# A change to a kernel

A Trainium2 kernel in Tile. Each change is traced through the code before it is run; then its result is given, and at the end why.

## The inputs

From the reference program:

~~~python
D_MODEL = 1024
BATCH = 1
SEQ = 1024
DEPTH = 1
HYENA_WIDTH = D_MODEL // 2
ATTN_WIDTH = D_MODEL - HYENA_WIDTH
ATTN_HEAD_DIM = 64
ATTN_HEADS = ATTN_WIDTH // (2 * ATTN_HEAD_DIM)
IN_WIDTH = 3 * HYENA_WIDTH + 3 * ATTN_WIDTH
FILTER_EMB_DIM = 33
FILTER_ORDER = 64
FILTER_TARGET = 1e-2
FILTER_FAST_DECAY_PCT = 0.3
FILTER_SLOW_DECAY_PCT = 1.5
D_FF = 4 * D_MODEL
ROPE_THETA = 10000.0
Q_BLOCK = 128
NORM_EPS = 1e-6
SUBLN_EPS = 1e-5
kernel_name = 'hybrid_hyena_diffattn_encoder_block'
F32 = jnp.float32
_first_inputs = setup_inputs
_narrow_inputs = setup_inputs
~~~

The reference program's inputs, by name, type and shape:

~~~text
x: float32 [1, 1024, 1024]
attn_pre_gain: float32 [1, 1024]
attn_post_gain: float32 [1, 1024]
w_in: float32 [1, 1024, 3072]
conv_w: float32 [1, 3, 1536]
conv_b: float32 [1, 1536]
filt_w1: float32 [1, 33, 64]
filt_b1: float32 [1, 64]
filt_w2: float32 [1, 64, 64]
filt_b2: float32 [1, 64]
filt_w3: float32 [1, 64, 64]
filt_b3: float32 [1, 64]
filt_w4: float32 [1, 64, 1024]
filt_freq: float32 [1, 64]
filt_bias: float32 [1, 512]
lam_q1: float32 [1, 64]
lam_k1: float32 [1, 64]
lam_q2: float32 [1, 64]
lam_k2: float32 [1, 64]
subln_gain: float32 [1, 128]
w_out: float32 [1, 1024, 1024]
mlp_pre_gain: float32 [1, 1024]
mlp_post_gain: float32 [1, 1024]
w_up: float32 [1, 1024, 4096]
w_down: float32 [1, 4096, 1024]
~~~

## The kernel

This version passes the check below. Parts that the changes do not touch are left out, as marked.

~~~python
import math
import concourse.bass as bass
import concourse.tile as tile
from concourse import mybir
from concourse.masks import make_identity
from concourse._compat import with_exitstack
F32 = mybir.dt.float32
F32R = mybir.dt.float32r
I32 = mybir.dt.int32
AF = mybir.ActivationFunctionType
ALU = mybir.AluOpType
AX = mybir.AxisListType
PSUM = bass.MemoryType.PSUM
P = 128
D = 1024
L = 1024
KT = D // P
# ... lines 18 to 20 left out
NF = 32
# ... lines 22 to 46 left out
LASTCUT = ((0, 512), (512, 256), (768, 256))
ET = mybir.EngineType
MAN = {ET.PE, ET.DVE, ET.Activation}
# ... lines 50 to 57 left out
def encoder_block(ctx, tc, a, out):
    nc = tc.nc
    mm = nc.tensor.matmul
    act = nc.scalar.activation
    V = nc.vector
    G = nc.gpsimd
    cp = ctx.enter_context(tc.tile_pool(name="cp", bufs=1))
    sm = ctx.enter_context(tc.tile_pool(name="sm", bufs=4))
# ... lines 66 to 69 left out
    def slot(tag, shape, dt, name):
        return S.tile(shape, dt, tag=tag, bufs=NBUF[tag], name=name)
    def bank(name, tag=None):
        if tag is None:
            tag = "ttox"[turn[0] % 4]
            turn[0] += 1
        return ps.tile([P, 512], F32, tag=tag, bufs=2 if tag == "t" else 1, name=name)
    def bank2(name):
        return ps.tile([P, 1024], F32, tag="b2", bufs=2, name=name)
# ... lines 79 to 84 left out
        V.tensor_scalar(out=r.bitcast(I32), in0=v.bitcast(I32), scalar1=-0.5, scalar2=1597463007.0,
                        op0=ALU.mult, op1=ALU.add)
        V.tensor_scalar(out=h, in0=v, scalar1=-0.5, scalar2=None, op0=ALU.mult)
        yield
        for _ in range(3):
# ... lines 90 to 96 left out
    def mean_rstd(ssq, n, name):
        v = sm.tile([P, n], F32, tag="rs_v", name=name + "_v")
        r = sm.tile([P, n], F32, tag="rs_r", name=name + "_r")
        t = sm.tile([P, n], F32, tag="rs_t", name=name + "_t")
        act(out=t, in_=ssq, func=AF.Sqrt, scale=1.0 / D, bias=eps_t)
        V.tensor_scalar(out=v, in0=ssq, scalar1=-0.5 / D, scalar2=-0.5 * EPS, op0=ALU.mult, op1=ALU.add)
        V.reciprocal(out=r, in_=t)
        if n == 1:
            V.scalar_tensor_tensor(out=t, in0=r, scalar=v, in1=r, op0=ALU.mult, op1=ALU.mult)
        else:
            V.tensor_tensor(out=t, in0=r, in1=r, op=ALU.mult)
            V.tensor_tensor(out=t, in0=t, in1=v, op=ALU.mult)
        V.scalar_tensor_tensor(out=r, in0=t, scalar=1.5, in1=r, op0=ALU.add, op1=ALU.mult)
        return r
    def rounded(eng, out, in_):
        if eng == "A":
            act(out=out, in_=in_, func=AF.Copy)
        else:
            (G if eng == "P" else V).tensor_copy(out=out, in_=in_)
    def less(eng, out, in_, hi):
        (G if eng == "P" else V).tensor_tensor(out=out, in0=in_, in1=f32(hi), op=ALU.subtract)
# ... lines 118 to 126 left out
    ov = out[0].rearrange("(p j) d -> j p d", j=8)
    xs = []
    def load_x(i):
        xt = slot("T", [P, D], F32, f"x{i}")
# ... lines 131 to 142 left out
        for n, nm in enumerate(("filt_b1", "filt_b2", "filt_b3", "filt_freq")):
# ... lines 144 to 152 left out
        V.tensor_copy(out=to, in_=colp[:, 0:n])
# ... lines 154 to 159 left out
    def col_raw(w, c, name, tag="W"):
        raw = slot(tag, [P, KT, P], F32, name + "_raw")
        nc.sync.dma_start(out=raw, in_=w.rearrange("(k p) n -> p k n", p=P)[:, :, c * P:(c + 1) * P])
        return raw
    def col_split(raw, name, tag="W"):
        return col_split_as(raw, name, tag, [P, KT, P])
    def col_split_as(raw, name, tag, shape, eng="P"):
        hi = slot(tag, shape, F32R, name + "_hi")
        act(out=hi, in_=raw, func=AF.Copy)
        lo = slot(tag, shape, F32R, name + "_lo")
# ... lines 170 to 175 left out
    def pair_raw(t, pr):
        c0 = 1536 + 512 * t + 256 * pr
        raws = []
        for kh in range(2):
            raw = slot("W", [P, 4, 256], F32, f"wq{t}{pr}{kh}_raw")
# ... lines 181 to 183 left out
    def pair_split(raws, t, pr, z):
        hi = slot("W", [P, KT, P], F32R, f"wq{t}{pr}{z}_hi")
        lo = slot("W", [P, KT, P], F32R, f"wq{t}{pr}{z}_lo")
# ... lines 187 to 191 left out
    def project_k(c, hf, k):
# ... lines 193 to 196 left out
        hi, lo = wcols[c]
# ... lines 198 to 216 left out
    def norm1_t(hf, k):
        tp = bank(f"n1t{hf}_{k}")
        for i in range(4):
            nc.tensor.transpose(out=tp[:, i * P:(i + 1) * P], in_=xn[4 * hf + i][:, k * P:(k + 1) * P], identity=ident)
        hi = slot("A", [P, 512], F32R, f"hT{k}_{hf}_0")
        lo = slot("A", [P, 512], F32R, f"hT{k}_{hf}_1")
        act(out=hi, in_=tp, func=AF.Identity, scale=pre_gain(k))
        V.scalar_tensor_tensor(out=lo, in0=tp, scalar=pre_gain(k), in1=f32(hi), op0=ALU.mult, op1=ALU.subtract)
        hT[k][0][hf], hT[k][1][hf] = hi, lo
    with tc.manual_schedule(engines=MAN | {ET.Pool}):
# ... lines 227 to 270 left out
    def short_conv(c, tag, name):
        pt = project(c)
# ... lines 273 to 286 left out
    SLOT = [((0, 2, 1, 3)[j % 4], j // 4) for j in range(8)]
# ... lines 288 to 291 left out
    ADD, SUB, MUL = ALU.add, ALU.subtract, ALU.mult
    def tt(eng, out, x, y, op):
        (G if eng == "P" else V).tensor_tensor(out=out, in0=x, in1=y, op=op)
# ... lines 295 to 298 left out
        nc.scalar.copy(out=t, in_=pt)
        return t
    def sum_diff(bank_of, j, name):
        hi = copied(bank_of(j + 4), f"c{name}{j}")
        lo = bank_of(j)
# ... lines 304 to 354 left out
        V.scalar_tensor_tensor(out=oo[:, 0, RE], in0=cr1[0], scalar=-1.0, in1=a1[:, RE], op0=MUL, op1=SUB)
# ... lines 356 to 364 left out
    def filter_mlp():
# ... lines 366 to 370 left out
        for g in range(2):
            lo = g * 64
# ... lines 373 to 392 left out
        V.tensor_tensor(out=wsd[:, 0, :], in0=w4[:, 0, :], in1=w4[:, 1, :], op=ALU.add)
        V.tensor_tensor(out=wsd[:, 1, :], in0=w4[:, 0, :], in1=w4[:, 1, :], op=ALU.subtract)
# ... lines 395 to 397 left out
        hs = [sm.tile([P, 512], F32R, tag="gr", bufs=2, name=f"h3{g}") for g in range(2)]
        hl = slot("B", [P, 512], F32R, "h3l")
        for g in range(2):
            own, other = slice(64 * g, 64 * g + 64), slice(64 - 64 * g, 128 - 64 * g)
            act(out=hs[g][own], in_=h[own], func=AF.Copy)
            V.tensor_tensor(out=hl[own], in0=h[own], in1=f32(hs[g][own]), op=ALU.subtract)
            G.dma_start(out=hs[g][other], in_=hl[own])
        return hs, ws
    def filter_spectrum(hf):
        dec = []
        for i in range(2):
            t = slot("T", [P, 4, 256], F32, f"dec{hf}_{i}")
            nc.sync.dma_start(out=t, in_=a["c_decay"][4 * i:4 * i + 4, :, hf * 256:hf * 256 + 256].rearrange("t p c -> p t c"))
            dec.append(t)
        fb = slot("T", [1, 256], F32, f"fb{hf}")
        nc.sync.dma_start(out=fb, in_=a["filt_bias"][:, hf * 256:hf * 256 + 256])
        hsd = [[slot("B", [P, 2, 2, 256], F32R, f"hsd{hf}_{j}_{s}") for s in range(2)] for j in range(4)]
        for i in range(8):
            g, n0 = i // 4, (i % 4) * P
            pt = bank(f"hsp{hf}_{i}")
            own = slice(64 * g, 64 * g + 64)
            ptv = pt.rearrange("p (s c) -> p s c", s=2)
            mm(out=ptv, lhsT=hs3[g][:, n0:n0 + P], rhs=ws4[0][:, :, hf * 256:hf * 256 + 256], start=True, stop=False)
            mm(out=ptv, lhsT=hs3[g][own, n0:n0 + P], rhs=ws4[1][own, :, hf * 256:hf * 256 + 256], start=False, stop=True)
            t = slot("T", [P, 2, 256], F32, f"hst{hf}_{i}")
            for s in range(2):
                V.tensor_tensor(out=t[:, s, :], in0=pt[:, s * 256:s * 256 + 256], in1=dec[i // 4][:, i % 4, :], op=ALU.mult)
            if i == 0:
                V.tensor_tensor(out=t[0:1, 0, :], in0=t[0:1, 0, :], in1=fb, op=ALU.add)
            j, rt = SLOT[i]
            act(out=hsd[j][0][:, rt], in_=t, func=AF.Copy)
            less(EHS[i % len(EHS)], hsd[j][1][:, rt], t, hsd[j][0][:, rt])
        nm = f"g{hf}"
        def product(cs):
            def of(j):
                pt = bank(f"{'bo'[cs]}{j}{nm}")
                for s in range(2):
                    dft(pt, 256 * s, j, (cs + s) % 2, lambda j, o: hsd[SLOT[j][0]][o][:, SLOT[j][1], s, :])
                return pt
# ... lines 437 to 443 left out
    def conv_unit(hf, uv):
        c0, nm = hf * 256, f"u{hf}"
        bk, cp_ = {}, {}
        def fetch(j, copy=None):
            pt = bk[j] = bank(f"b{j}{nm}")
            for cs in range(2):
                dft(pt, cs * 256, j, cs, lambda j, o: uv[SLOT[j][0]][o][:, SLOT[j][1], c0:c0 + 256])
            if copy:
                cp_[j] = sm.tile([P, 512], F32, tag="gr", bufs=2, name=f"{copy}{j}{nm}")
                nc.scalar.copy(out=cp_[j], in_=pt)
        def sum_diff_(j, name):
            t = pairs(f"sd{name}{j}")
            tt("V", t[:, 0, :], bk[j], cp_[j + 4], ADD)
# ... lines 457 to 460 left out
        def filters(kt):
            out = []
            for m in range(2):
                g = slot("T", [P, 2, 2, 256], F32, f"G{m}{nm}{kt}")
# ... lines 465 to 476 left out
        tt("V", ev1[:, 0, :], p2, p6, ADD)
# ... lines 478 to 486 left out
        for t, n, w, op in ((ex, 0, 0, ADD), (ex, 1, 0, SUB), (ey, 0, 1, SUB), (ey, 1, 1, ADD)):
# ... lines 488 to 493 left out
        tt("V", op_, oc, od, ADD)
# ... lines 495 to 501 left out
        tt("V", nx[:, 0, :], ex[:, 0, :], o0, ADD)
# ... lines 503 to 505 left out
        for o_, i_, c_, op in ((nx, RE, 0, SUB), (nx, IM, 1, ADD), (ex, RE, 0, ADD), (ex, IM, 1, SUB)):
            tt("V", o_[:, 1, i_], ex[:, 1, i_], cr0[c_], op)
# ... lines 508 to 511 left out
        V.scalar_tensor_tensor(out=oo[:, 0, RE], in0=cr1[0], scalar=-1.0, in1=a1[:, RE], op0=MUL, op1=SUB)
# ... lines 513 to 517 left out
        tt("V", oo[:, 1, IM], a1[:, IM], cr1[1], ADD)
        yield T256
        ny = pairs(f"ny{nm}")
        for o_, sgs in ((ny, (-HALF, HALF)), (ey, (HALF, -HALF))):
            for n, sg in enumerate(sgs):
                V.scalar_tensor_tensor(out=o_[:, n, :], in0=oo[:, n, :], scalar=sg, in1=ey[:, n, :], op0=MUL, op1=ADD)
                yield T512
        yield from unit_product(1, hf, (ny, ey), gs)
    def unit_product(kt, hf, X, gs):
        u = 2 * kt + hf
        nm = f"u{hf}{kt}"
        for m in range(2):
            g = gs[m]
            x = X[m].rearrange("p s (c n) -> p s c n", c=2)
            t2 = slot("T", [P, 2, 2, 256], F32, f"t2{m}{nm}")
            for c in range(2):
                V.tensor_tensor(out=t2[:, :, c, :], in0=x[:, :, 1 - c, :], in1=g[:, :, 1, :], op=ALU.mult)
                yield T512
            for c in range(2):
                V.tensor_tensor(out=x[:, :, c, :], in0=x[:, :, c, :], in1=g[:, :, 0, :], op=ALU.mult)
# ... lines 538 to 540 left out
            V.tensor_tensor(out=x[:, :, 1, :], in0=x[:, :, 1, :], in1=t2[:, :, 1, :], op=ALU.add)
            yield T512
        ab = slot("T", [P, 2, 512], F32, f"ab{nm}")
        df = slot("T", [P, 2, 512], F32, f"df{nm}")
        y0, y1, y2, y3 = (X[m][:, s] for m, s in ((0, 0), (1, 0), (1, 1), (0, 1)))
        V.tensor_tensor(out=ab[:, 0, :], in0=y0, in1=y1, op=ALU.add)
        yield T512
        V.tensor_tensor(out=ab[:, 1, :], in0=y2, in1=y3, op=ALU.add)
        yield T512
        V.tensor_tensor(out=df[:, 0, :], in0=y0, in1=y1, op=ALU.subtract)
        yield T512
        V.tensor_tensor(out=df[:, 1, 0:256], in0=y3[:, 256:512], in1=y2[:, 256:512], op=ALU.subtract)
        yield T256
        V.tensor_tensor(out=df[:, 1, 256:512], in0=y2[:, 0:256], in1=y3[:, 0:256], op=ALU.subtract)
        yield T256
        pq = [slot("T", [P, 2, 512], F32, f"pq{m}{nm}") for m in range(2)]
        for m, t in ((0, ab), (1, df)):
            V.tensor_tensor(out=pq[m][:, 0, :], in0=t[:, 0, :], in1=t[:, 1, :], op=ALU.add)
# ... lines 559 to 564 left out
    for step in ORDER:
# ... lines 566 to 571 left out
        else:
            convs[step] = short_conv(step, "U", f"sc{step}")
            if step >= 8:
                x1c = convs[step - 4]
                V.tensor_tensor(out=x1c, in0=x1c, in1=convs[step], op=ALU.mult)
                uvT.append(x1c)
    uv = [[slot("B", [P, 2, HW], F32R, f"uv{j}_{s}") for s in range(2)] for j in range(4)]
    def turn_uv():
        order = (4, 0, 6, 2, 5, 1, 7, 3)
        tps = {}
        def turn(j):
            tp = tps[j] = bank(f"uvt{j}")
            for c in range(4):
                nc.tensor.transpose(out=tp[:, c * P:(c + 1) * P], in_=uvT[c][:, j * P:(j + 1) * P], identity=ident)
            act(out=uv[SLOT[j][0]][0][:, SLOT[j][1], :], in_=tp, func=AF.Copy)
        turn(order[0])
        for n, j in enumerate(order):
            if n + 1 < 8:
                turn(order[n + 1])
            hi, lo = (uv[SLOT[j][0]][s][:, SLOT[j][1], :] for s in range(2))
            less("V", lo, tps[j], hi)
            yield T512
    qk_dram = [tc.dram_tile([NH, 2, 2, DH, L], F32, name=f"qk{t}") for t in range(2)]
    rope = [cp.tile([P, L], F32, tag=f"gb{i + 1}", name=f"rope{i}") for i in range(2)]
    for i in range(2):
        nc.sync.dma_start(out=rope[i], in_=a["c_rope"][i])
    def turned_by(t, out, pt, table):
        if t == 0:
            V.scalar_tensor_tensor(out=out, in0=pt, scalar=DH ** -0.5, in1=table, op0=MUL, op1=MUL)
        else:
            V.tensor_tensor(out=out, in0=pt, in1=table, op=MUL)
    x0_dram = [tc.dram_tile([P, L], F32, name=f"x0d{c}") for c in range(4)]
# ... lines 604 to 615 left out
    def stream(c, marks):
        for n in range(16):
            for fn in marks.get(n, ()):
# ... lines 619 to 622 left out
    def rotary_a(t, pr, pa):
        nm = f"{t}{pr}"
        ac, as_ = (slot("U", [P, L], F32, f"a{x}{nm}") for x in "cs")
# ... lines 626 to 629 left out
    def rotary_b(t, pr, pb, ac, as_):
        nm = f"{t}{pr}"
        bs, bc = (slot("U", [P, L], F32, f"b{x}{nm}") for x in "sc")
# ... lines 633 to 635 left out
        for z, (x_, y_, op) in enumerate(((ac, bs, SUB), (bc, as_, ADD))):
            tt("V", x_, x_, y_, op)
            hi, lo = y_.bitcast(F32R), x_.bitcast(F32R)
            act(out=hi, in_=x_, func=AF.Copy)
            tt("P", lo, x_, y_, SUB)
            for s_, half in enumerate((hi, lo)):
                nc.sync.dma_start(out=qk_dram[t][2 * pr:2 * pr + 2, :, s_, 32 * z:32 * z + 32, :].rearrange("h c j l -> (h c) j l"),
                                  in_=f32(half))
    with tc.manual_schedule(engines=MAN):
# ... lines 645 to 658 left out
        for n, (t, pr) in enumerate(todo):
# ... lines 660 to 665 left out
        for c in range(4):
            stream(c, {4: [lambda: x0_next(c + 1)]} if c < 3 else {})
            o = short_conv(c, "U", f"x0_{c}")
# ... lines 669 to 673 left out
    def v_weights(pr):
        ws = []
        for kh in range(2):
            nm = f"wv{pr}{kh}"
            raw = slot("B", [P, 4, 256], F32, nm + "_raw")
            nc.sync.dma_start(out=raw, in_=a["w_in"][0].rearrange("(k p) n -> p k n", p=P)[:, 4 * kh:4 * kh + 4, 2560 + pr * 256:2816 + pr * 256])
            ws.append(col_split_as(raw, nm, "B", [P, 4, 256], ELV[pr]))
        return ws
    def v_tile(pr, ws, i, pt, col):
        hf, q0 = i // 4, (i % 4) * P
        n = 0
        for k in range(KT):
            for (s, o) in ((0, 0), (1, 0), (0, 1)):
                mm(out=pt[:, col:col + 256], lhsT=hT[k][s][hf][:, q0:q0 + P], rhs=ws[k // 4][o][:, k % 4, :],
                   start=(n == 0), stop=(n == 3 * KT - 1))
                n += 1
    def v_out(pr, i, n, pt):
        if (pr, i // 4) not in vv:
            vv[pr, i // 4] = slot("B", [P, 4, 256], F32, f"v{pr}{i // 4}")
        act(out=vv[pr, i // 4][:, i % 4:i % 4 + n, :].rearrange("p i e -> p (i e)"), in_=pt[:, 0:256 * n], func=AF.Copy)
    wv = [v_weights(0)]
    for i in range(0, 8, 2):
        pt = bank(f"v0_{i}")
        for e in range(2):
            v_tile(0, wv[0], i + e, pt, 256 * e)
        v_out(0, i, 2, pt)
    wv.append(v_weights(1))
    ycat = [[[None, None] for _ in range(2)] for _ in range(8)]
    def ycat_tile(c):
        for hf in range(2):
            for s in range(2):
                ycat[c][hf][s] = slot("A", [P, 512], F32R, f"yc{c}_{hf}{s}")
    inv = {}
    pqs = {}
    def inverse_load(j, hf):
        if hf == 0:
            inv[j] = slot("A", [P, 2, 2, P], F32, f"inv{j}")
            nc.sync.dma_start(out=inv[j].rearrange("p e s r -> p (e s r)"), in_=a["c_inv"][j])
        raw = [slot("A", [P, 512], F32, f"pqr{j}{hf}{kt}") for kt in range(2)]
        for kt in range(2):
            nc.sync.dma_start(out=raw[kt], in_=q_dram[2 * kt + hf][j % 2][:, j // 2, :])
        pqs[j, hf, "raw"] = raw
        pqs[j, hf, 0] = slot("A", [P, 512], F32, f"pqs{hf}{j}")
        pqs[j, hf, 1] = raw[0]
        xg = slot("A", [P, 2, 256], F32, f"xg{j}{hf}")
# ... lines 719 to 722 left out
    def inverse_split(j, hf):
        ra, rb = pqs[j, hf, "raw"]
        q = pqs[j, hf, 0]
        if j == 0:
            tt(EIV[0], q, ra, rb, ADD)
            yield
            tt(EIV[1], ra, ra, rb, SUB)
        elif j == 2:
            tt(EIV[0], q[:, RE], ra[:, RE], rb[:, IM], SUB)
            tt(EIV[0], q[:, IM], ra[:, IM], rb[:, RE], ADD)
            yield
            tt(EIV[1], ra[:, RE], ra[:, RE], rb[:, IM], ADD)
            tt(EIV[1], ra[:, IM], ra[:, IM], rb[:, RE], SUB)
        else:
            sm_, df_ = (IM, RE) if j == 1 else (RE, IM)
            sd = sm.tile([P, 512], F32, tag="gr", bufs=2, name=f"sd{j}{hf}")
            tt(EIV[2], sd[:, df_], rb[:, RE], rb[:, IM], SUB)
            tt(EIV[2], sd[:, sm_], rb[:, RE], rb[:, IM], ADD)
            yield
            if j == 1:
                V.scalar_tensor_tensor(out=q, in0=sd, scalar=HALF, in1=ra, op0=MUL, op1=ADD)
                yield
                V.scalar_tensor_tensor(out=ra, in0=sd, scalar=-HALF, in1=ra, op0=MUL, op1=ADD)
            else:
                for z, sg in ((RE, -HALF), (IM, HALF)):
                    V.scalar_tensor_tensor(out=q[:, z], in0=sd[:, z], scalar=sg, in1=ra[:, z], op0=MUL, op1=ADD)
                    V.scalar_tensor_tensor(out=ra[:, z], in0=sd[:, z], scalar=-sg, in1=ra[:, z], op0=MUL, op1=ADD)
                    yield
    def inverse(j, hf):
        pt = pqs[j, hf, "o"] = bank(f"iv{hf}{j}", "x")
        for cc in range(2):
            for e in range(2):
                for cs in range(2):
                    mm(out=pt[:, cc * 256 + e * P:cc * 256 + e * P + P],
                       lhsT=pqs[j, hf, e][:, cs * 256 + cc * P:cs * 256 + cc * P + P],
                       rhs=inv[j][:, e, cs, :], start=(cs == 0), stop=(cs == 1))
    def inverse_gate(j, hf):
        xg, pt = pqs[j, hf], pqs[j, hf, "o"]
        for cc in range(2):
            V.scalar_tensor_tensor(out=xg[:, cc, :], in0=pt[:, cc * 256:cc * 256 + 256], scalar=1.0 / 1024.0,
                                   in1=xg[:, cc, :], op0=ALU.mult, op1=ALU.mult)
    def inverse_out(j, hf):
        xg = pqs[j, hf]
        for cc in range(2):
            for e in range(2):
                d0, d1 = (ycat[2 * hf + cc][e][s][:, j * P:j * P + P] for s in range(2))
                rounded(EYC[0], d0, xg[:, cc, e * P:e * P + P])
                less(EYC[1], d1, xg[:, cc, e * P:e * P + P], d0)
    lamv = slot("B", [P, 4, DH], F32, "lamv")
    for n, nm in enumerate(("lam_q1", "lam_k1", "lam_q2", "lam_k2")):
        nc.sync.dma_start(out=lamv[:, n, :], in_=a[nm].broadcast_to([P, DH]))
    lsum = cp.tile([P, 2], F32, name="lsum")
    lprod = slot("B", [P, 2, DH], F32, "lprod")
    for n in range(2):
        V.tensor_tensor(out=lprod[:, n, :], in0=lamv[:, 2 * n, :], in1=lamv[:, 2 * n + 1, :], op=ALU.mult)
    V.tensor_reduce(out=lsum, in_=lprod, axis=AX.X, op=ALU.add)
# ... lines 779 to 781 left out
    V.tensor_tensor(out=nlam, in0=lexp[:, 1:2], in1=lexp[:, 0:1], op=ALU.subtract)
    V.tensor_scalar(out=nlam, in0=nlam, scalar1=LAM_INIT, scalar2=None, op0=ALU.subtract)
    stacks = {}
    def load_stacks(hd):
        even = hd % 2 == 0
        for c in range(2):
            q = slot("W" if even else "T", [P, L], F32R, f"stQ{hd}{c}")
            k = slot("W" if even else "B", [P, L], F32R, f"stK{hd}{c}")
            G.dma_start(out=q, in_=qk_dram[0][hd, c])
            G.dma_start(out=k, in_=qk_dram[1][hd, c, 0:1].broadcast_to([2, DH, L]))
            stacks[hd, "Q", c], stacks[hd, "K", c] = q, k
            k = slot("W" if even else "T", [P, L], F32R, f"stk{hd}{c}")
            G.dma_start(out=k, in_=qk_dram[1][hd, c, 1:2].broadcast_to([2, DH, L]))
            stacks[hd, "k", c] = k
    soft = {}
    def score(n):
        hd, qt = divmod(n, 8)
        nm = f"{hd}_{qt}"
        if qt == 0:
            soft[hd, "r0"] = sm.tile([P, 8], F32, tag="r0s", name=f"r0s{hd}")
        soft["m", n] = sm.tile([P, 2], F32, tag="nmax", name="nm" + nm)
        soft["r", n] = sm.tile([P, 2], F32, tag="r1", name="r1" + nm)
        soft["s", n] = [bank2(f"s{e}_{nm}") for e in range(2)]
        qs = slice(qt * P, qt * P + P)
        halves = [slice(kh * 512, kh * 512 + 512) for kh in range(2)]
        for e in range(2):
            for z, part in enumerate("Kk"):
                for ks in halves:
                    mm(out=soft["s", n][e][:, ks], lhsT=stacks[hd, "Q", e][:, qs], rhs=stacks[hd, part, e][:, ks],
                       start=(z == 0), stop=(z == 1))
    def exponential(n, e):
        hd, qt = divmod(n, 8)
        nmax = soft["m", n]
        V.tensor_reduce(out=nmax[:, e:e + 1], in_=soft["s", n][e], axis=AX.X, op=ALU.max, negate=True)
        pc = slot("U", [P, L], F32, f"p{e}_{n}")
        act(out=pc, in_=soft["s", n][e], func=AF.Exp, bias=nmax[:, e:e + 1],
            accum_out=soft[hd, "r0"][:, qt:qt + 1] if e == 0 else soft["r", n][:, 0:1])
# ... lines 819 to 821 left out
        V.reciprocal(out=r1[:, 1:2], in_=r1[:, 0:1])
    def ratio(n):
        hd, qt = divmod(n, 8)
        r1 = soft["r", n]
        V.scalar_tensor_tensor(out=r1[:, 1:2], in0=r1[:, 1:2], scalar=nlam, in1=soft[hd, "r0"][:, qt:qt + 1],
                               op0=ALU.mult, op1=ALU.mult)
    def mix(n):
        pp, r1 = [soft["p", n, e] for e in range(2)], soft["r", n]
        V.scalar_tensor_tensor(out=pp[0], in0=pp[1], scalar=r1[:, 1:2], in1=pp[0], op0=ALU.mult, op1=ALU.add)
    def weights_t(n):
        wt = soft["wt", n] = slot("T", [P, 2, 512], F32, f"wt{n}")
        tps = [bank(f"wtp{n}{g}", "t") for g in range(2)]
# ... lines 834 to 837 left out
        for g in range(2):
            act(out=wt[:, g, :], in_=tps[g], func=AF.Copy)
    def values(n):
        h, i = divmod(n, 4)
        hd = h // 2
        if i == 0:
            soft["ov", h] = bank(f"o{h}", "o")
            if h % 2 == 0:
                soft["ss", hd] = sm.tile([P, 8], F32, tag="oss", name=f"oss{hd}")
        wt = soft["wt", n]
        for k in range(KT):
            mm(out=soft["ov", h][:, i * P:(i + 1) * P], lhsT=wt[:, k // 4, (k % 4) * P:(k % 4) * P + P],
               rhs=vv[hd // 2, k // 4][:, k % 4, (hd % 2) * P:(hd % 2) * P + P], start=(k == 0), stop=(k == 7))
    def values_out(n):
        h, i = divmod(n, 4)
        if i == 0:
            soft["o", h] = slot("B", [P, 2, 512], F32, f"os{h}")
        osb, op = soft["o", h], soft["ov", h]
        act(out=osb[:, 1, i * P:(i + 1) * P], in_=op[:, i * P:(i + 1) * P], func=AF.Square,
            accum_out=soft["ss", h // 2][:, 4 * (h % 2) + i:4 * (h % 2) + i + 1])
        if i == 3:
            act(out=osb[:, 0, :], in_=op, func=AF.Copy)
    def norm_scale(hd, hfs):
        n, c0 = 4 * len(hfs), 4 * hfs[0]
        v = sm.tile([P, n], F32, tag=f"rs_v{n}", bufs=2, name=f"vsl{hd}{c0}")
        r0s = soft[hd, "r0"][:, c0:c0 + n]
        V.scalar_tensor_tensor(out=v, in0=r0s, scalar=SUB_EPS, in1=r0s, op0=ALU.mult, op1=ALU.mult)
        yield
        V.scalar_tensor_tensor(out=v, in0=soft["ss", hd][:, c0:c0 + n], scalar=1.0 / P, in1=v, op0=ALU.mult, op1=ALU.add)
        yield
        r = yield from rsqrt(v, n, f"sl{hd}{c0}")
        for z, hf in enumerate(hfs):
            osb = soft["o", 2 * hd + hf]
            V.tensor_tensor(out=osb[:, 1, :].rearrange("p (i e) -> p i e", i=4),
                            in0=osb[:, 0, :].rearrange("p (i e) -> p i e", i=4),
                            in1=r[:, 4 * z:4 * z + 4].rearrange("p (i o) -> p i o", o=1).broadcast_to([P, 4, P]),
                            op=ALU.mult)
            if z + 1 < len(hfs):
                yield
    def norm_t(h):
        tp = soft["ot", h] = bank(f"ot{h}", "x")
        for i in range(4):
            nc.tensor.transpose(out=tp[:, i * P:(i + 1) * P], in_=soft["o", h][:, 1, i * P:(i + 1) * P], identity=ident)
    def norm_hi(h):
# ... lines 882 to 884 left out
        act(out=ycat[4 + hd][hf][0], in_=soft["ot", h], func=AF.Copy, scale=sub8)
    def norm_lo(h):
        yd = ycat[4 + h // 2][h % 2]
        V.scalar_tensor_tensor(out=yd[1], in0=soft["ot", h], scalar=sub8, in1=f32(yd[0]), op0=MUL, op1=SUB)
    wo = {}
    def out_weights(k, eng):
        tag = "WWWBBUUU"[k]
        wo[k] = [slot(tag, [P, D], F32R, f"wo{k}{s}") for s in range(2)]
        hi, lo = wo[k]
        for h_ in range(2):
            sl = slice(h_ * 512, h_ * 512 + 512)
            raw = sm.tile([P, 512], F32, tag="gr", bufs=2, name=f"wo_raw{k}{h_}")
            nc.sync.dma_start(out=raw, in_=a["w_out"][0, k * P:(k + 1) * P, sl])
            rounded(eng[0], hi[:, sl], raw)
            less(eng[1], lo[:, sl], raw, hi[:, sl])
# ... lines 900 to 903 left out
    def out_product(i, cs):
        hf, q0 = i // 4, (i % 4) * P
        if i not in mixed:
            mixed[i] = bank2(f"mix{i}")
        for c in cs:
            for n, (s, o) in enumerate(((0, 0), (0, 1), (1, 0))):
                for mh in range(2):
                    sl = slice(mh * 512, mh * 512 + 512)
                    mm(out=mixed[i][:, sl], lhsT=ycat[c][hf][s][:, q0:q0 + P], rhs=wo[c][o][:, sl],
# ... lines 913 to 917 left out
    def run(n, *fns):
        for fn, args in plan.get(n, ()):
# ... lines 920 to 923 left out
    def tick():
        for key in list(slow):
            try:
                next(slow[key])
                return
            except StopIteration:
                del slow[key]
    def finish(fn, *args):
        for _ in slow.pop((fn, args), ()):
# ... lines 933 to 937 left out
    def second_half(j, hf):
        for _ in halves.pop((j, hf)):
            pass
    def v_second(i):
        pt = soft["v1", i] = bank(f"v1_{i}", "x")
        v_tile(1, wv[1], i, pt, 0)
# ... lines 944 to 947 left out
    for i, n in enumerate(VSTEP):
# ... lines 949 to 952 left out
    for p, n in zip(pieces, PSTEP):
# ... lines 954 to 970 left out
    for k, n in enumerate(WSTEP):
# ... lines 972 to 976 left out
    with tc.manual_schedule(engines=MAN):
# ... lines 978 to 1011 left out
    gb1 = cp.tile([P, D], F32, tag="gb1", name="gb1")
    nc.sync.dma_start(out=gb1, in_=a["attn_post_gain"].broadcast_to([P, D]))
    gb2 = cp.tile([P, D], F32, tag="gb2", name="gb2")
    nc.sync.dma_start(out=gb2, in_=a["mlp_pre_gain"].broadcast_to([P, D]))
    SINGLE = ("tt", "ox")
    x1_dram = [tc.dram_tile([P, D], F32, name=f"x1d{i}") for i in range(8)]
    h2T = [None] * 8
    res, junks, turned = {}, {}, {}
    def post_load(i):
        xt = slot("T", [P, D], F32, f"xr{i}")
        nc.sync.dma_start(out=xt, in_=xv[i])
        res[i] = (xt, slot("B", [P, D], F32, f"mt{i}"), sm.tile([P, 2], F32, tag="sq", name=f"sq{i}"))
    def post_square(i):
        xt, t, sq = res[i]
        junk = sm.tile([P, D], mybir.dt.bfloat16, tag="gr", bufs=2, name=f"ms{i}")
        junks[i] = junk
        act(out=junk, in_=mixed[i], func=AF.Square, accum_out=sq[:, 0:1])
        V.tensor_tensor(out=t, in0=mixed[i], in1=gb1, op=ALU.mult)
        r = mean_rstd(sq[:, 0:1], 1, f"pn{i}")
        V.scalar_tensor_tensor(out=xt, in0=t, scalar=r, in1=xt, op0=ALU.mult, op1=ALU.add)
        nc.sync.dma_start(out=x1_dram[i], in_=xt)
    def post_norm(i):
        xt, t, sq = res[i]
        act(out=junks[i], in_=xt, func=AF.Square, accum_out=sq[:, 1:2])
        V.tensor_tensor(out=t, in0=xt, in1=gb2, op=ALU.mult)
        r = mean_rstd(sq[:, 1:2], 1, f"n2{i}")
        V.tensor_scalar(out=t, in0=t, scalar1=r, scalar2=None, op0=ALU.mult)
    def norm2_t(i):
        if i == 0:
            for pr in range(4):
                ts = [slot("T" if pr < 3 else "B", [P, 2, 512], F32R, f"h2T{pr}{s}") for s in range(2)]
# ... lines 1043 to 1045 left out
        turned[i] = [bank(f"n2t{i}{g}", SINGLE[0 if i > 5 else i % 2][g]) for g in range(2)]
# ... lines 1047 to 1052 left out
    def x_tiles(nm, dt=F32R):
        return [slot("A", [P, 512], dt, f"x{nm}{k}") for k in range(4)]
    def x_tiles2(nm, tag, dt=F32R):
        ts = [slot(tag, [P, 2, 512], dt, f"x{nm}{z}") for z in range(2)]
        return [ts[k // 2][:, k % 2, :] for k in range(4)]
    def norm2_split(i):
        q = slice((i % 4) * P, (i % 4) * P + P)
        if i < 4:
            for g in range(2):
                for k in range(4):
                    act(out=h2T[4 * g + k][0][:, q], in_=turned[i][g][:, k * P:(k + 1) * P], func=AF.Copy)
                for k in range(4):
                    less("V", h2T[4 * g + k][1][:, q], turned[i][g][:, k * P:(k + 1) * P], h2T[4 * g + k][0][:, q])
            return
        if i == 4:
            XB["B11"] = [[h2T[k][s_] for k in range(4)] for s_ in range(2)]
            XB["B21"] = [[h2T[4 + k][s_] for k in range(4)] for s_ in range(2)]
            for nm in ("B22", "T1", "T3"):
                XF[nm] = x_tiles(nm + "f", F32)
        b12 = sm.tile([P, 512], F32, tag="gr", bufs=2, name=f"b12{i}")
        act(out=b12, in_=turned[i][0], func=AF.Copy)
        for k in range(4):
            act(out=XF["B22"][k][:, q], in_=turned[i][1][:, k * P:(k + 1) * P], func=AF.Copy)
        for k in range(4):
            V.tensor_tensor(out=XF["T1"][k][:, q], in0=turned[i][0][:, k * P:(k + 1) * P], in1=f32(h2T[k][0][:, q]), op=SUB)
        for k in range(4):
            V.tensor_tensor(out=XF["T3"][k][:, q], in0=turned[i][1][:, k * P:(k + 1) * P], in1=b12[:, k * P:(k + 1) * P], op=SUB)
        for k in range(4):
            V.tensor_tensor(out=XF["T1"][k][:, q], in0=XF["T1"][k][:, q], in1=f32(h2T[k][1][:, q]), op=SUB)
    def x_second():
        XF["T2"] = XF["T4"] = x_tiles2("T2f", "T", F32)
        for k in range(4):
            V.tensor_tensor(out=XF["T2"][k], in0=XF["B22"][k], in1=XF["T1"][k], op=SUB)
    def x_fourth():
        for s_, op in ((0, SUB), (1, ADD)):
            for k in range(4):
                x, y = f32(XB["B21"][s_][k]), XF["T2"][k]
                V.tensor_tensor(out=y, in0=(x, y)[s_], in1=(y, x)[s_], op=op)
    def x_split(nm):
        XB[nm] = [x_tiles(nm + "h"), x_tiles2(nm + "l", "B") if nm in ("T3", "T4") else x_tiles(nm + "l")]
        for k in range(4):
            act(out=XB[nm][0][k], in_=XF[nm][k], func=AF.Copy)
            less("V", XB[nm][1][k], XF[nm][k], XB[nm][0][k])
    NP = NF // 2
    EARLY = 6
    gd = [tc.dram_tile([P, L], F32, name=f"gu{f}") for f in range(NF)]
    XOF = {1: "B11", 2: "B21", 3: "B22", 4: "T4", 5: "T1", 6: "T2", 7: "T3"}
    WOF = {1: "A11", 2: "A12", 3: "S4", 4: "A22", 5: "S1", 6: "S2", 7: "S3"}
    WTAG = {"A11": "W", "A12": "W", "A22": "W", "S1": "B", "S2": "B", "S3": "B", "S4": "T"}
    wp, uraw, xb2, bx, gts, early = {}, {}, {}, {}, {}, {}
    def first_weights(p, tag, eng="P"):
        raw = col_raw(a["w_up"][0], 2 * p, f"wu{p}", tag)
        return raw
    def first_split(p, raw, tag, eng="P"):
        if tag == "A":
            for n, z in (("A11", 0), ("A12", 1)):
                hi, lo = (slot("A", [P, 4, P], F32R, f"wu{p}{n}{s_}") for s_ in range(2))
                act(out=hi, in_=raw[:, 4 * z:4 * z + 4, :], func=AF.Copy)
                less(eng, lo, raw[:, 4 * z:4 * z + 4, :], hi)
                wp[p, n] = hi, lo
            return
        hi, lo = col_split_as(raw, f"wu{p}", tag, [P, KT, P], eng)
        for n, z in (("A11", 0), ("A12", 1)):
            wp[p, n] = hi[:, 4 * z:4 * z + 4, :], lo[:, 4 * z:4 * z + 4, :]
    def up_raws(p):
        uraw[p] = []
        for z in range(2):
            raw = slot("U", [P, 4, 256], F32, f"wur{p}{z}")
            nc.sync.dma_start(out=raw, in_=a["w_up"][0].rearrange("(k p) n -> p k n", p=P)[:, 4 * z:4 * z + 4, p * 256:p * 256 + 256])
            uraw[p].append(raw)
    def block(p, n):
        return uraw[p][int(n[2]) - 1][:, :, (int(n[1]) - 1) * P:int(n[1]) * P]
    def piece(p, n):
        t = slot("W" if n == "S4" and p < 2 else WTAG[n], [P, 2, 4, P], F32R, f"w{n}_{p}")
        wp[p, n] = t[:, 0], t[:, 1]
        return t
    def direct(p, n, eng="V"):
        piece(p, n)
        hi, lo = wp[p, n]
        act(out=hi, in_=block(p, n), func=AF.Copy)
        less(eng, lo, block(p, n), hi)
    OVER = {"S1": "A22", "S3": "A21", "S2": "A11", "S4": "A12"}
    def sums(p, eng="V"):
        e = G if eng == "P" else V
        a11, a12, a21, a22 = (block(p, n) for n in ("A11", "A12", "A21", "A22"))
        e.tensor_tensor(out=a22, in0=a21, in1=a22, op=ADD)
# ... lines 1139 to 1141 left out
    def split(p, n, eng="V"):
        piece(p, n)
        hi, lo = wp[p, n]
        act(out=hi, in_=block(p, OVER[n]), func=AF.Copy)
        less(eng, lo, block(p, OVER[n]), hi)
    def product(p, m, out):
        w, x = wp[p, WOF[m]], XB[XOF[m]]
        for k in range(4):
            for n, (s_, o) in enumerate(((0, 0), (0, 1), (1, 0))):
                mm(out=out, lhsT=w[s_][:, k, :], rhs=x[o][k],
                   start=(m in (1, 2, 5) and k == 0 and n == 0), stop=(k == 3 and n == 2), skip_group_check=m in (3, 4, 6, 7))
    def squared(c):
        V.scalar_tensor_tensor(out=c, in0=c, scalar=0.0, in1=c, op0=ALU.max, op1=ALU.mult)
    def store(f, t, h=None):
        sl = slice(0, L) if h is None else slice(512 * h, 512 * h + 512)
        nc.gpsimd.dma_start(out=gd[f][:, sl], in_=t)
    def xbank(p):
        if p in (4, 5):
            if p not in xb2:
                xb2[p] = bank(f"ux{p}", "t")
            return xb2[p]
        q, half = (p % 2, p // 2) if p < 4 else (p, 0)
        if q not in xb2:
            xb2[q] = bank2(f"ux{q}")
        return xb2[q][:, 512 * half:512 * half + 512]
    def early_sum(p):
        if p >= 4:
            if p not in early:
                early[p] = sm.tile([P, 512], F32, tag="gr", bufs=2, name=f"gc{p}")
# ... lines 1171 to 1173 left out
        return early[p // 2][:, p % 2, :]
    def rows1(p):
        if p not in gts:
            gts[p] = [slot("U", [P, 2, 512], F32, f"ga{p}"), None]
        return gts[p][0]
    def rows2(p):
        if gts[p][1] is None:
            gts[p][1] = cp.tile([P, 2, 512], F32, tag=f"gb{p % 2 + 1}", name=f"gb_{p}")
        return gts[p][1]
    def m1(p):
        product(p, 1, xbank(p))
        c = early_sum(p) if p < EARLY else rows1(p)[:, 0, :]
        act(out=c, in_=xbank(p), func=AF.Copy)
    def m2(p):
        y = bank(f"uy{p}", "ox"[p % 2] if p < EARLY else "t")
        product(p, 2, y)
        c = early_sum(p) if p < EARLY else rows1(p)[:, 0, :]
        V.tensor_tensor(out=c, in0=y, in1=c, op=ADD)
        squared(c)
        if p < EARLY:
            store(2 * p, c, 0)
    def m6(p):
        product(p, 6, xbank(p))
        act(out=rows1(p)[:, 1, :], in_=xbank(p), func=AF.Copy)
    def m5(p):
        bx[p] = bank(f"uz{p}", "ox"[p % 2])
        product(p, 5, bx[p])
    def m7(p):
        product(p, 7, xbank(p))
        c = rows2(p)[:, 1, :]
        act(out=c, in_=xbank(p), func=AF.Copy)
        V.tensor_tensor(out=c, in0=bx[p], in1=c, op=ADD)
        squared(c)
    def m4(p):
        product(p, 4, xbank(p))
        c = rows2(p)[:, 0, :]
        act(out=c, in_=xbank(p), func=AF.Relu)
        V.tensor_tensor(out=c, in0=xbank(p), in1=c, op=MUL)
        store(2 * p + 1, rows2(p).rearrange("p h n -> p (h n)"))
    def m3(p):
        product(p, 3, bx[p])
        c = rows1(p)[:, 1, :]
        V.tensor_tensor(out=c, in0=bx[p], in1=c, op=ADD)
        squared(c)
        if p < EARLY:
# ... lines 1219 to 1224 stand in the diff
            post_load(i)
            if i not in mixed:
                out_product(i, range(KT))
            if i == 4:
                fr[0] = first_weights(0, "B")
            if i == 6:
                fr[1] = first_weights(1, "B")
            if i == 7:
                for p in (2, 3):
                    fr[p] = first_weights(p, "W")
                fr[4] = first_weights(4, "B")
                up_raws(0)
                fr[5] = first_weights(5, "B")
                first_split(1, fr[1], "A")
            back = range(2) if i == 2 else (i - 1,) if i > 2 else ()
            for b in back:
                norm2_t(b)
            post_square(i)
            if i == 7:
                norm2_split(6)
            post_norm(i)
            if i < 7:
                for b in back:
                    norm2_split(b)
            if i == 5:
                first_split(0, fr[0], "B")
        up_raws(1)
        m1(0)
        first_split(2, fr[2], "W", "V")
        m2(0)
        m1(1)
        norm2_t(7)
        norm2_split(7)
        m2(1)
        first_split(3, fr[3], "W", "V")
        m1(2)
        x_second()
        m2(2)
        first_split(4, fr[4], "B", "V")
        x_split("T1")
        m1(3)
        m2(3)
        first_split(5, fr[5], "B", "V")
        m1(4)
        direct(0, "A22")
        sums(0)
        split(0, "S1")
        m2(4)
        x_split("T2")
        m1(5)
        split(0, "S2")
        m2(5)
        x_split("T3")
        split(0, "S3")
        m5(0)
        direct(1, "A22")
        sums(1)
        split(1, "S1")
        m6(0)
        split(1, "S2")
        x_split("B22")
        split(1, "S3")
        split(0, "S4")
        up_raws(2)
        m7(0)
        m5(1)
        x_fourth()
        m6(1)
        m3(0)
        x_split("T4")
        direct(2, "A22")
        sums(2)
        split(2, "S1")
        m7(1)
        split(2, "S2")
        split(1, "S4")
        up_raws(3)
        m4(0)
        for p in range(2, EARLY):
            m5(p)
            split(p, "S3")
            if p + 1 == EARLY:
                direct(p + 1, "A11")
                direct(p + 1, "A12")
            direct(p + 1, "A22")
            sums(p + 1)
            m6(p)
            if p + 1 < EARLY:
                split(p + 1, "S1")
            m3(p - 1)
            split(p, "S4")
            up_raws(p + 2)
            m7(p)
            if p + 1 < EARLY:
                split(p + 1, "S2")
            m4(p - 1)
        for p in range(EARLY, NP):
            more = p + 1 < NP
# ... lines 1323 to 1328 stand in the diff
                split(p, "S1")
                m2(p)
            else:
                split(p, "S1")
                m2(p)
                m4(p - 1)
            split(p, "S3")
            m3(p - 1)
            split(p, "S4")
# ... lines 1338 to 1414 stand in the diff
    u = (u + 0x7FF + ((u >> 12) & 1)) & ~np.uint64(0xFFF)
    return u.astype(np.uint32).view(np.float32)
def _constants():
    import numpy as np
    f4 = np.float32
    tau = (8 * np.arange(P)[None, :] + np.arange(8)[:, None]).reshape(-1)
    th = 2.0 * np.pi / 2048.0
    kk = np.arange(P)
    def parts(m):
        hi = _round12(m)
        return np.stack([hi, _round12(m - hi.astype(np.float64))])
    fwd = np.zeros((4, P, 2, 2, 2, P), f4)
    for j in range(8):
        ang = th * np.outer(8 * np.arange(P) + j, kk + 0.5)
        for cs, m in enumerate((np.cos(ang), np.sin(ang))):
            fwd[j // 2, :, j % 2, cs] = parts(m).transpose(1, 0, 2)
    inv = np.zeros((4, P, 2, 2, P), f4)
    for j in range(8):
        ang = th * np.outer(kk + 0.5, 8 * np.arange(P) + j)
        for cs, m in enumerate((np.cos(ang), np.sin(ang))):
            inv[j % 4, :, j // 4, cs] = m
    bands = 16
    t = np.linspace(0.0, 1.0, L, dtype=f4)[:, None]
    w = f4(2.0 * math.pi / L) * np.arange(L, dtype=f4)[:, None]
    f = np.linspace(1e-4, bands - 1, bands, dtype=f4)[None, :]
    fw = (f * w).astype(f4)
    z = np.concatenate([t, np.cos(fw), -np.sin(fw)], axis=-1).astype(f4)[tau]
    zt = np.zeros((P, 512), f4)
    zt[0:33] = z[0:512].T
    zt[64:97] = z[512:1024].T
    max_decay = math.log(1e-2) / 0.3
    min_decay = math.log(1e-2) / 1.5
    deltas = np.linspace(min_decay, max_decay, HW, dtype=f4)[None, :]
    dec = np.exp(-t * np.abs(deltas)).astype(f4)[tau].reshape(8, P, HW)
    invf = (f4(10000.0) ** (-np.arange(0, DH, 2, dtype=f4) / f4(DH))).astype(f4)
    ang = (np.arange(L, dtype=f4)[:, None] * invf[None, :]).astype(f4)[tau].T
    co, si = np.cos(ang), np.sin(ang)
    rope = np.stack([np.concatenate([co] * 4), np.concatenate([si] * 4)]).astype(f4)
    return {"c_fwd": fwd.reshape(4, P, 1024), "c_inv": inv.reshape(4, P, 512), "c_z": zt,
            "c_decay": dec, "c_rope": rope}
_INS = ["x", "attn_pre_gain", "attn_post_gain", "w_in", "conv_w", "conv_b", "filt_w1", "filt_b1", "filt_w2", "filt_b2",
        "filt_w3", "filt_b3", "filt_w4", "filt_freq", "filt_bias", "lam_q1", "lam_k1", "lam_q2", "lam_k2", "subln_gain",
        "w_out", "mlp_pre_gain", "mlp_post_gain", "w_up", "w_down"]
def kernel(**inputs):
    import numpy as np
# ... lines 1460 to 1468 left out
    out = nc.dram_tensor("out_0_dram", (1, L, D), F32, kind="ExternalOutput").ap()
# ... lines 1470 to 1473 left out
~~~

## The check

Each version is built for the chip and then run in the instruction-level simulator with its race detector on. The run must end, and the outputs must be finite and agree with the reference within bounds. A version can fail by a data race, a semaphore race, a deadlock, NaN or inf, wrong values, a read of memory that it has not written, or a refusal by the build. The simulator fills memory that was never written with NaN and refuses most reads of bytes that still belong to an earlier tile. Tile gives a tile its slot at its first write; tiles of one tag take their slots in the order in which the code first writes them, while other ready work may be reordered; a deadlock over slots is found when the kernel is built.

## Change 1, to the kernel above

~~~diff
--- before.py
+++ after.py
@@ -1219,6 +1219,83 @@
             store(2 * p, c, 1)
         else:
             store(2 * p, rows1(p).rearrange("p h n -> p (h n)"))
+    PC = 4
+    NCH = NP // PC
+    SEQ = [(c, m) for c in range(NCH) for m in ((1, 2, 6, 5, 3, 7, 4) if c == NCH - 1 else (1, 2, 6, 5, 7, 3, 4))]
+    DOF = {1: ("A11", "B11"), 2: ("A12", "B21"), 3: ("S4", "B22"), 4: ("A22", "T4"), 5: ("S1", "T1"), 6: ("S2", "T2"), 7: ("S3", "T3")}
+    SUMS = {0: (("S1", "A21", ADD, "A22", None), ("S2", "S1", SUB, "A11", None),
+                ("T1", "B12", SUB, "B11", "B11"), ("T2", "B22", SUB, "T1", None)),
+            1: (("S4", "A12", SUB, "S2", "A12"),),
+            2: (("S3", "A11", SUB, "A21", "A21"), ("T3", "B22", SUB, "B12", "B12")),
+            3: (("T4", "B21", SUB, "T2", "B21"),)}
+    ACC = {1: "C11", 2: "C11", 6: "C12", 3: "C12", 5: "C22", 7: "C22", 4: "C21"}
+    blk, dp, acc, dbank, seen = {}, {}, {}, {}, set()
+    def down_raws(p, z):
+        far = z == 1 and p % PC >= 2
+        g = slot("B" if far else "U", [P, 2, 512], F32, f"dg{p}{z}")
+        nc.sync.dma_start(out=g.rearrange("p h n -> p (h n)"), in_=gd[2 * p + z])
+        w = slot("B" if far else "W", [P, 2, 512], F32, f"dw{p}{z}")
+        nc.sync.dma_start(out=w.rearrange("p h n -> p (h n)"), in_=a["w_down"][0, (2 * p + z) * P:(2 * p + z + 1) * P, :])
+        for h in range(2):
+            blk[p, f"A{h + 1}{z + 1}"] = g[:, h, :]
+            blk[p, f"B{z + 1}{h + 1}"] = w[:, h, :]
+    def down_sums(p, n):
+        for to, x, op, y, over in SUMS.get(n, ()):
+            out_ = blk[p, over] if over else slot("A", [P, 512], F32, f"d{to}{p}")
+            V.tensor_tensor(out=out_, in0=blk[p, x], in1=blk[p, y], op=op)
+            blk[p, to] = out_
+    def down_split(p, m):
+        for nm, tag in zip(DOF[m], "TB"):
+            t = slot(tag, [P, 2, 512], F32R, f"dp{nm}{p}")
+            dp[p, nm] = t[:, 0, :], t[:, 1, :]
+            act(out=t[:, 0, :], in_=blk[p, nm], func=AF.Copy)
+            less("V", t[:, 1, :], blk[p, nm], t[:, 0, :])
+    def down_bank(c, m, tp):
+        if m in (1, 4, 6, 7):
+            if m == 1:
+                dbank[c, "x", tp] = bank(f"dx{c}{tp}", "ttox"[tp])
+            return dbank[c, "x", tp]
+        k = "y" if m == 2 else "z"
+        if (c, k, tp % 2) not in dbank:
+            dbank[c, k, tp % 2] = bank2(f"d{k}{c}{tp % 2}")
+        return dbank[c, k, tp % 2][:, 512 * (tp // 2):512 * (tp // 2) + 512]
+    def down_mm(c, m, j, tp):
+        p = PC * c + j
+        g, w = (dp[p, n] for n in DOF[m])
+        for n, (s_, o) in enumerate(((0, 0), (0, 1), (1, 0))):
+            mm(out=down_bank(c, m, tp), lhsT=g[s_][:, tp * P:tp * P + P], rhs=w[o],
+               start=(m in (1, 2, 5) and j == 0 and n == 0), stop=(j == PC - 1 and n == 2), skip_group_check=m in (3, 4, 6, 7))
+    def down_out(c, m, tp):
+        nm = ACC[m]
+        first = (nm, tp) not in acc
+        if first:
+            acc[nm, tp] = slot("A", [P, 512], F32, f"ya{nm}{tp}")
+        y = acc[nm, tp]
+        if first:
+            nc.scalar.copy(out=y, in_=down_bank(c, m, tp))
+        else:
+            V.tensor_tensor(out=y, in0=down_bank(c, m, tp), in1=y, op=ADD)
+        if c == NCH - 1 and m in (2, 3, 7, 4):
+            half_out(tp + (4 if nm[1] == "2" else 0), int(nm[2]) - 1, y, m == 4 and tp == 3)
+    fin = {}
+    def half_out(i, mh, y, last):
+        if i not in fin:
+            xt = slot("W", [P, D], F32, f"xo{i}")
+            nc.sync.dma_start(out=xt, in_=x1_dram[i])
+            fin[i] = xt, slot("U", [P, D], F32, f"ot{i}"), sm.tile([P, 4], F32, tag="sq", name=f"so{i}")
+        xt, t, sq = fin[i]
+        sl = slice(mh * 512, mh * 512 + 512)
+        junk = sm.tile([P, 512], F32, tag="gr", bufs=2, name=f"os_{i}{mh}")
+        act(out=junk, in_=y, func=AF.Square, accum_out=sq[:, mh:mh + 1])
+        (V if last else G).tensor_tensor(out=t[:, sl], in0=y, in1=gb3[:, sl], op=MUL)
+        if i in seen:
+            V.tensor_tensor(out=sq[:, 2:3], in0=sq[:, 0:1], in1=sq[:, 1:2], op=ADD)
+            r = mean_rstd(sq[:, 2:3], 1, f"on{i}")
+            for h in range(2):
+                s2 = slice(h * 512, h * 512 + 512)
+                V.scalar_tensor_tensor(out=xt[:, s2], in0=t[:, s2], scalar=r, in1=xt[:, s2], op0=MUL, op1=ADD)
+                nc.sync.dma_start(out=ov[i][:, s2], in_=xt[:, s2])
+        seen.add(i)
     with tc.manual_schedule(engines=MAN | {ET.Pool}):
         fr = {}
         for i in range(8):
@@ -1323,6 +1400,10 @@
             if more and p > EARLY:
                 up_raws(p + 1)
             m1(p)
+            if not more:
+                for z in range(2):
+                    for j in range(PC):
+                        down_raws(j, z)
             split(p, "S2")
             if p < NP - 1:
                 m4(p - 1)
@@ -1338,77 +1419,45 @@
             m6(p)
             if more:
                 direct(p + 1, "A11")
+            else:
+                down_split(0, 1)
             m5(p)
             if more:
                 direct(p + 1, "A12")
+            else:
+                down_split(1, 1)
             m7(p)
             if more:
                 direct(p + 1, "A22")
                 sums(p + 1)
+        down_split(2, 1)
         m3(NP - 1)
+        down_split(3, 1)
         m4(NP - 1)
     gb3 = cp.tile([P, D], F32, tag="gb1", name="gb3")
     nc.sync.dma_start(out=gb3, in_=a["mlp_post_gain"].broadcast_to([P, D]))
-    yacc = [[slot("A", [P, 512], F32, f"ya{i}{mh}") for mh in range(2)] for i in range(8)]
-    CF = 2
-    NC = NF // CF
-    gsp, downs = {}, {}
-    def g_parts(f):
-        raw = slot("W", [P, L], F32, f"gr{f}")
-        nc.sync.dma_start(out=raw, in_=gd[f])
-        hi, lo = gsp[f] = [slot("B", [P, L], F32R, f"g{f}{s_}") for s_ in range(2)]
-        rounded("A", hi, raw)
-        less("V", lo, raw, hi)
-    def down_parts(f):
-        raw = slot("W", [P, D], F32, f"wd_raw{f}")
-        nc.sync.dma_start(out=raw, in_=a["w_down"][0, f * P:(f + 1) * P, :])
-        hi, lo = downs[f] = [slot("T", [P, D], F32R, f"wd{f}{s_}") for s_ in range(2)]
-        rounded("A", hi, raw)
-        less("V", lo, raw, hi)
-    for f in range(CF):
-        down_parts(f)
-        g_parts(f)
-    for c in range(NC):
-        for i in range(8):
-            q0 = i * P
-            last = c == NC - 1 and i == 7
-            pd = [bank(f"dn{c}_{i}_{mh}", SINGLE[i % 2][mh]) for mh in range(2)]
-            parts = LASTCUT if last else ((0, 512), (512, 512))
-            order = [(ft, n, z) for ft in range(CF) for n in range(3) for z in range(len(parts))]
-            if last:
-                order.sort(key=lambda o_: o_[2])
-            for ft, n, z in order:
-                s_, o = ((0, 0), (0, 1), (1, 0))[n]
-                m0, w = parts[z]
-                mm(out=pd[m0 // 512][:, m0 % 512:m0 % 512 + w], lhsT=gsp[CF * c + ft][s_][:, q0:q0 + P], rhs=downs[CF * c + ft][o][:, m0:m0 + w],
-                   start=(ft == 0 and n == 0), stop=(ft == CF - 1 and n == 2))
-            if c == NC - 1:
-                xt = slot("W", [P, D], F32, f"xo{i}")
-                nc.sync.dma_start(out=xt, in_=x1_dram[i])
-                t = slot("U", [P, D], F32, f"ot{i}")
-                sq = sm.tile([P, 4], F32, tag="sq", name=f"so{i}")
-                junk = sm.tile([P, D], mybir.dt.bfloat16, tag="gr", bufs=2, name=f"os_{i}")
-            for z, (m0, w) in enumerate(parts):
-                ys = yacc[i][m0 // 512][:, m0 % 512:m0 % 512 + w]
-                pt = pd[m0 // 512][:, m0 % 512:m0 % 512 + w]
-                if c == 0:
-                    nc.scalar.copy(out=ys, in_=pt)
+    with tc.manual_schedule(engines=MAN):
+        for n, (c, m) in enumerate(SEQ):
+            idx = n % 7
+            wide = c == NCH - 1 and idx >= 3
+            for j in range(PC):
+                if wide:
+                    for j2 in range(PC):
+                        down_mm(c, m, j2, j)
                 else:
-                    V.tensor_tensor(out=ys, in0=pt, in1=ys, op=ALU.add)
-                if c == NC - 1:
-                    act(out=junk[:, m0:m0 + w], in_=ys, func=AF.Square, accum_out=sq[:, z:z + 1])
-                    eng = V if last and z == len(parts) - 1 else G
-                    eng.tensor_tensor(out=t[:, m0:m0 + w], in0=ys, in1=gb3[:, m0:m0 + w], op=ALU.mult)
-            if c == NC - 1:
-                for z in range(1, len(parts)):
-                    V.tensor_tensor(out=sq[:, z:z + 1], in0=sq[:, z - 1:z], in1=sq[:, z:z + 1], op=ALU.add)
-                r = mean_rstd(sq[:, len(parts) - 1:len(parts)], 1, f"on{i}")
-                for mh in range(2):
-                    sl = slice(mh * 512, mh * 512 + 512)
-                    V.scalar_tensor_tensor(out=xt[:, sl], in0=t[:, sl], scalar=r, in1=xt[:, sl], op0=ALU.mult, op1=ALU.add)
-                    nc.sync.dma_start(out=ov[i][:, sl], in_=xt[:, sl])
-            if c + 1 < NC and i % 2 == 1:
-                (down_parts if i % 4 == 1 else g_parts)(CF * c + CF + i // 4)
+                    for tp in range(4):
+                        down_mm(c, m, j, tp)
+                if n + 1 < len(SEQ):
+                    c2, m2_ = SEQ[n + 1]
+                    down_split(PC * c2 + j, m2_)
+                    down_sums(PC * c + j, idx)
+                    if c + 1 < NCH and idx in (3, 5):
+                        down_raws(PC * c + PC + j, (idx - 3) // 2)
+                if wide:
+                    down_out(c, m, j)
+            if not wide:
+                for tp in range(4):
+                    down_out(c, m, tp)
 def _round12(x):
     import numpy as np
     u = np.ascontiguousarray(x, np.float32).view(np.uint32).astype(np.uint64)
~~~

### Trace

1. Hunks in order.
- Hunk 1 adds a seven-product down projection: `down_raws` (tags U, W, B), `down_sums` (tag A or in place), `down_split` (T, B, F32R), `down_bank` (banks "ttox", `bank2`), `down_mm`, `down_out` (`acc`, tag A), `half_out` (W, U, "sq", "gr").
- Hunk 2 adds eight `down_raws(j, z)` after `m1(NP-1)`.
- Hunk 3 adds four `down_split(j, 1)` in the up tail, removes `yacc`, `g_parts`, `down_parts` and the old loop, and adds a loop over `SEQ` (28 steps) in a manual schedule of PE, DVE and ACT.

2. Algebra. For pair p, A(h,z) = g of f=2p+z, token half h. B(z,h) = w_down rows of f, column half h. So C = A·B in 2×2 blocks.
- S1=A21+A22, S2=S1−A11, S3=A11−A21, S4=A12−S2.
- T1=B12−B11, T2=B22−T1, T3=B22−B12, T4 here = B21−T2, the negative of the textbook form.
- P1=A11B11, P2=A12B21, P3=S4B22, P4=A22T4, P5=S1T1, P6=S2T2, P7=S3T3.
- Bank x starts at m=1 and accumulates P1, +P6, +P7, +P4. Bank z holds P5, then +P3.
- Normal order 1,2,6,5,7,3,4: C11 gets x=P1, then P2. C12 gets P1+P6 (m6), then z=P5+P3 (m3). C22 gets P5 (m5), then P1+P6+P7 (m7). C21 gets P1+P6+P7+P4, which with the negated T4 is U3−P4. All four match.
- Last order 1,2,6,5,3,7,4 gives the same sums, since m3 touches only z and C22 read P5 earlier.

3. Are sums made before they are split, and do in-place writes destroy a needed block? At step idx, trip j, the split for the next product comes first, then `down_sums(p, idx)`.
- idx0: split A12, B21. Then S1, S2 and T2 go to new A tiles, and T1 overwrites B11, whose split was made earlier.
- idx1: split S2, T2. Then S4 overwrites A12, already split at idx0.
- idx2: split S1, T1 (`blk[p,"T1"]` is the B11 storage). Then S3 overwrites A21 (last read by S1), and T3 overwrites B12 (last read by T1).
- idx3: split S3, T3 (last chunk: S4, B22). Then T4 overwrites B21, and T2 is intact.
- idx4: split S4, B22 (last chunk: S3, T3). idx5: split A22, T4. idx6: split the next chunk's A11, B11, loaded at idx3 with z=0.
- A12 and B21 of the next chunk load at idx5 with z=1 and are first read at its idx0.
Every name is written before its first read.

4. `gd` reads. Hunk 2 reads gd[0..7], i.e. p=0..3, stored in the early phase. Chunk 3 reads gd[24..31] at chunk 2 idx3 and idx5, after `m3(15)` and `m4(15)` stored gd[30] and gd[31]. These are `tc.dram_tile` tiles, tracked as in the removed `g_parts`.

5. PSUM bits. Each `down_bank` output is [P,512] fp32, one whole bank. With `bank2`, tp=0,2 share a tile but use its two separate banks. The Trainium skill, "PSUM — Partial Sum Buffer", states that a start flag clears bits only in the bank holding the output, so groups tp and tp+2 do not disturb each other. m=6,7,4,3 accumulate without start on bits left set by m=1 or m=5, and reads by ACT or DVE leave the bits alone. In the wide steps (m=3,7,4 of chunk 3), `down_mm(c, m, j2, j)` keeps j2 as the contraction index, so the flags are unchanged in meaning.

6. PSUM slots. x takes t, t, o, x. y takes both b2 slots at m=2. z needs both again at m=5, after `down_out(c,2,·)` has read y at the end of idx1. The next chunk's y waits on the z reads at idx5, and its x waits on `down_out(c,4,·)`. All these reads come earlier in DVE order. The first x banks wait on the up tail's `m3(15)` and `m4(15)` readers, which are traced before. No bank cycle appears.

7. `half_out` indices. m=2 gives C11 → tile tp, mh 0. m=3 gives C12 → tp, mh 1. m=7 gives C22 → tp+4, mh 1. m=4 gives C21 → tp+4, mh 0. Each call falls on the last add to that accumulator in chunk 3. The second visit has `i in seen`, with both `sq[:,0]` and `sq[:,1]` and both halves of `t` written. GpSimd reads `y` and `gb3` in SBUF only, so it touches no PSUM operand.

8. Do the small pools hold?
- "sq" has 4 slots from `sm` bufs=4. Tiles 0–3 are first written at idx1 and released at idx4; tiles 4–7 are written at idx5. The peak is four, which fits.
- "gr" junk is [P,512] fp32, 2 KiB, equal to the former bf16 [P,1024], and each tile has one ACT writer.

9. Can the large tags close a cycle under fixed engine order? Live counts follow.
- T: four splits of the current product plus one new one, giving 5; in wide steps up to 8, since `down_mm(c, m, j2, j)` keeps all four until j=3. At idx3 of chunk 3, PE trip j=1 needs no DVE work of trip 0, so a stalled split waits only on matmuls. Those accumulate into z, whose P5 reads at wide idx3 come after them. Wide idx4 matmuls into z bank j wait on `down_out(c,5,j)`, which sits behind splits in DVE order. The slots that those splits wait for are freed by matmuls that need no DVE work of idx3, so the chain resolves.
- B: 4 far raws plus up to 8 splits, and 4 more far raws from idx5.
- U: 6 g raws, plus 4 next at idx3 while A21 storage (S3) lives until the idx3 split. In chunk 3, 6 plus 4 `ot`.
- W: 6 w raws, plus 4 next or 4 `xo`. In hunk 2 these 6 sit on top of the up-phase pieces A12, A22 of p=15 and A22 of p=14.
- A: 16 `acc` plus 12 sums, while the XB tiles release after the up tail.
The `NBUF` lines are left out, so the counts cannot be compared. The `far` rule and the spacing of `down_raws` at idx 3 and 5 follow the points where older raws are released.

10. Removed waits. The old loop carried only Tile-generated dependencies and no hand-written semaphores, so none is lost. `LASTCUT` becomes unused. The new ACT copies into F32R and the DVE `less` use the operand forms of `split`. Each DVE add has at most one PSUM input.

11. Accuracy. Each product keeps the hi/lo three-term split, and the sums are fp32. The extra cancellation costs a few fp32 roundings on partial sums over 4 pairs.

12. Weighing. Algebra, write-before-read order, PSUM flags and output indices all close on printed lines. The open risk is a slot deadlock at build on U, W or B, which depends on slot counts not printed, and no printed line shows such a cycle. The riskiest new access is the flagless accumulation into bank x after its partial read. It is closed by `start=(m in (1, 2, 5) and j == 0 and n == 0)` on a whole bank, with Tile ordering the read before the next matmul. The forecast is a pass, with deadlock as the next candidate.

Verdict before the run: it passes the check (chance of passing: 66 in 100).

### Result

The version read memory that it had not written, or went out of bounds.

~~~text
RuntimeError: Attempt to read data for psum tensor dx00_8176 (id: 345) accessed memory that's potentially conflicting with
  - uy15_8022 (line 76, id: 342)
~~~

## Trying a fix

The message says that a read of PSUM tile `dx00_8176` met bytes still belonging to `uy15_8022`, allocated at line 76, in `bank`; ids 345 and 342 belong to them in that order. `dx00` is chunk 0, `tp` 0. In `down_bank`, the branch `if m == 1:` calls `bank` on every call, not once per group. `down_mm` calls it for each of three `n` in each of four trips `j`, so product 1 is scattered over twelve tiles. `down_out(0, 1, 0)` then makes a thirteenth, which no matmul writes, and `nc.scalar.copy` reads it. `uy15` shares tag "t". The repair must give all twelve matmuls, the read and products 6, 7 and 4 one tile; `down_bank` is where all of them obtain it. The y and z branch already guards by key.

~~~diff
--- before.py
+++ after.py
@@ -1253,5 +1253,5 @@
     def down_bank(c, m, tp):
         if m in (1, 4, 6, 7):
-            if m == 1:
+            if (c, "x", tp) not in dbank:
                 dbank[c, "x", tp] = bank(f"dx{c}{tp}", "ttox"[tp])
             return dbank[c, "x", tp]
~~~

Product 1 now opens each x bank once per chunk and token tile, and every later access finds that written tile. Four x banks on t, t, o, x live through a chunk, and two `bank2` tiles serve y and z, so no PSUM slot is added. The next chunk's first matmuls wait for `down_out(c, 4, tp)`, earlier in DVE order. SBUF tiles are unchanged and were already accepted by the build. A deadlock from the longer bank lives, or wrong values, remain possible but less likely than a pass. Chance of passing: 80 in 100.

The patched version passed the check.

The pass confirms the cure: the three product-1 matmuls of each trip and later users now share one bank, with no order beyond real uses and no part of the change given up; it was not run on a chip. "`nc.scalar.copy` reads it" likely names the wrong reader: ids 342 and 345 leave room for `uz15` and the first `dx00`, so the second `dx00`, written by the `n=1` matmul, was caught. Three other points of the try need mending. The thirteenth tile is unwritten only up to that copy: products 6, 7 and 4 write it afterwards. In each chunk y and z have two `bank2` tiles each, four in all, which take turns in the two slots. And `down_out(0, 4, tp)` is not in DVE order: C21 is new in chunk 0, so it is an `nc.scalar.copy`, and only from chunk 1 on is it a DVE add.

## Why change 1 failed

The first read at risk comes before `down_out`. In trip `j=0` for `tp` 0, `n=0` starts one tile, and `n=1`, with `start=False`, goes to another in the other slot of tag "t" (`bufs=2`). Earlier matmuls there left the written-bits set, so `n=1` accumulates and thereby reads the old tile's bytes.

The rule comes from the Trainium skill, "PSUM — Partial Sum Buffer": a matmul without the start flag adds where an earlier matmul left the bit set, and overwrites where it is clear.

Before the change, the down loop made `pd` once per `c` and `i`, outside the matmul loop, so the starting matmul, the accumulating ones and the reader used the same banks.

On a chip. A chip would be harmed too (not run). Stale data would be added, P1 would be scattered over several tiles, and `down_out` would read a tile nothing wrote.

The trace in hindsight. Step 5 went wrong. It said "Each `down_bank` output is [P,512] fp32, one whole bank" and checked flags only for m=6,7,4,3, assuming that repeated calls return the same tile. No step ran `down_mm(0, 1, 0, 0)` through n=0,1,2, though the y/z branch's `not in dbank` showed what the x branch lacked.

Three other steps rest on the same assumption:
- Step 2's "Bank x starts at m=1 and accumulates P1" is false for the failing version.
- Step 6's "x takes t, t, o, x" counts 4 tiles per chunk; there were 4×13 = 52.
- Step 12 picked the right area but closed it with the `start=` line, which covers only the first of the 13 tiles per tp.

Three smaller slips did not decide the result. Step 5 lists the wide steps of chunk 3 as m=3,7,4, but `idx >= 3` also takes in m=5. Step 6 has the first x banks wait on the readers of `m4(15)`, but that reads only `xbank(15)`, a `bank2` tile, whose slots y takes and not x. Step 6 also says "All these reads come earlier in DVE order", but in chunk 0 the read in `down_out(0, 4, tp)` is a copy on ScalarE.

The slot deadlock suspected in step 9 did not occur in the patched version, which has the same T, B, U, W and A allocations.

To carry over. Where a new helper both allocates and returns a PSUM tile and is called inside the matmul loop, count its calls on the first trips and check that the allocation is made once per accumulation group, by a lookup or by a call before the loop, so that the `start=True` matmul, the accumulating ones and the reader all name one tile.
